# A change to a kernel

A Trainium2 kernel in raw Bass for eight cores. Each change is traced through the code before it is run; then its result is given, and at the end why.

## The inputs

From the reference program:

~~~python
D_MODEL = 1024
BATCH = 32
SEQ = 2048
DEPTH = 1
DEC_BATCH = 32
DEC_SEQ = 32
PAST_LEN = 4096
CHUNK = 64
D_MIX = D_MODEL
D_LRU = D_MIX // 2
D_CONV = D_MIX - D_LRU
LRU_HEADS = 8
LRU_HEAD_DIM = D_LRU // LRU_HEADS
LRU_CONV_W = 4
LRU_C = 8.0
CM_KERNEL = 31
D_FF = ((8 * D_MODEL // 3 + 127) // 128) * 128
N_MOD = 9
EPS = 1e-6
ADA_SCALE = 0.02
kernel_name = "hybrid_rglru_conformer_stream_step"
def setup_inputs(seed: int = 0) -> dict:
    key = jax.random.key(seed)
    ks = jax.random.split(key, 40)
    def nrm(k, shape, scale):
        return jax.random.normal(k, shape, jnp.float32) * scale
    def gain(k, shape):
        return 1.0 + 0.1 * jax.random.normal(k, shape, jnp.float32)
    u = jax.random.uniform(ks[21], (DEPTH, D_LRU), jnp.float32, minval=0.9, maxval=0.999)
    a_base = u ** (1.0 / LRU_C)
    lru_lambda = jnp.log(a_base) - jnp.log1p(-a_base)
    return {
        "x_prompt": nrm(ks[0], (BATCH, SEQ, D_MODEL), 1.0),
        "x_sample": nrm(ks[1], (DEC_BATCH, DEC_SEQ, D_MODEL), 1.0),
        "state_lru_h": nrm(ks[2], (DEPTH, DEC_BATCH, D_LRU), 0.5),
        "state_lru_conv": nrm(ks[3], (DEPTH, DEC_BATCH, LRU_CONV_W - 1, D_LRU), 1.0),
        "state_cm_conv": nrm(ks[4], (DEPTH, DEC_BATCH, CM_KERNEL - 1, D_CONV), 1.0),
        "c_prompt": nrm(ks[5], (BATCH, D_MODEL), 1.0),
        "c_sample": nrm(ks[6], (DEC_BATCH, D_MODEL), 1.0),
        "w_ada": nrm(ks[7], (DEPTH, D_MODEL, N_MOD * D_MODEL), ADA_SCALE),
        "b_ada": nrm(ks[8], (DEPTH, N_MOD * D_MODEL), 0.01),
        "ffn1_g": gain(ks[9], (DEPTH, D_MODEL)),
        "ffn1_wg": nrm(ks[10], (DEPTH, D_MODEL, D_FF), D_MODEL ** -0.5),
        "ffn1_wu": nrm(ks[11], (DEPTH, D_MODEL, D_FF), D_MODEL ** -0.5),
        "ffn1_wd": nrm(ks[12], (DEPTH, D_FF, D_MODEL), D_FF ** -0.5),
        "mix_g": gain(ks[13], (DEPTH, D_MODEL)),
        "w_in": nrm(ks[14], (DEPTH, D_MODEL, 2 * D_LRU + 2 * D_CONV), D_MODEL ** -0.5),
        "lru_conv_w": nrm(ks[15], (DEPTH, LRU_CONV_W, D_LRU), LRU_CONV_W ** -0.5),
        "lru_conv_b": nrm(ks[16], (DEPTH, D_LRU), 0.01),
        "lru_wa": nrm(ks[17], (DEPTH, LRU_HEADS, LRU_HEAD_DIM, LRU_HEAD_DIM), LRU_HEAD_DIM ** -0.5),
        "lru_ba": nrm(ks[18], (DEPTH, D_LRU), 0.01),
        "lru_wx": nrm(ks[19], (DEPTH, LRU_HEADS, LRU_HEAD_DIM, LRU_HEAD_DIM), LRU_HEAD_DIM ** -0.5),
        "lru_bx": nrm(ks[20], (DEPTH, D_LRU), 0.01),
        "lru_lambda": lru_lambda,
        "cm_dw_w": nrm(ks[22], (DEPTH, CM_KERNEL, D_CONV), CM_KERNEL ** -0.5),
        "cm_dw_b": nrm(ks[23], (DEPTH, D_CONV), 0.01),
        "cm_ln_g": gain(ks[24], (DEPTH, D_CONV)),
        "cm_ln_b": nrm(ks[25], (DEPTH, D_CONV), 0.01),
        "out_g_lru": gain(ks[26], (DEPTH, D_LRU)),
        "out_g_conv": gain(ks[27], (DEPTH, D_CONV)),
        "w_out": nrm(ks[28], (DEPTH, D_MIX, D_MODEL), D_MIX ** -0.5),
        "ffn2_g": gain(ks[29], (DEPTH, D_MODEL)),
        "ffn2_wg": nrm(ks[30], (DEPTH, D_MODEL, D_FF), D_MODEL ** -0.5),
        "ffn2_wu": nrm(ks[31], (DEPTH, D_MODEL, D_FF), D_MODEL ** -0.5),
        "ffn2_wd": nrm(ks[32], (DEPTH, D_FF, D_MODEL), D_FF ** -0.5),
        "final_g": gain(ks[33], (D_MODEL,)),
    }
~~~

## The kernel

This version passes the check below. Parts that the changes do not touch are left out, as marked.

~~~python
import contextlib
import numpy as np
import concourse.bass as bass
import concourse.mybir as mybir
from concourse.bass_utils import run_bass_kernel_spmd
F32 = mybir.dt.float32
BF16 = mybir.dt.bfloat16
AF = mybir.ActivationFunctionType
ALU = mybir.AluOpType
NCORES = 8
D = 1024
DFF = 2816
NJ = DFF // 128
DL = 512
SEQ = 2048
DSEQ = 32
NPT = 4 * SEQ
NST = 4 * DSEQ
NTOK = NPT + NST
NSEQ = 8
EPS = 1e-6
TINY = 1e-18
NT = 512
NTILE = 17
NRES = 14
NSLOT = 2 * NTILE - NRES
RING = 4
KINDS = [1, 0, 2, 4, 3, 5, 7, 6, 8]
SETS = dict(silu="silu_and_others", gelu="gelu_apprx_tanh_and_others", ln="natural_log_exp_and_others")
TAB = 9 * 8 + 3 * 8 + 8 + 4 * 44 + 4 * 16
def ntok(t):
    return NT if t < 15 else 384 if t == 15 else 256
def col0(t):
    return NT * t if t <= 15 else 8064
def segs(t):
    if t < 16:
        return [(min(t // 4, 3), 0, ntok(t), 0)]
    return [(3, 0, 128, 0)] + [(4 + i, 128 + 32 * i, 32, 1 + i) for i in range(4)]
def fresh(t):
    return t < 16 and t % 4 == 0
def ends(t):
    return t in (3, 7, 11, 16)
def cu_width(t):
    return 30 * len(segs(t)) + ntok(t)
def pass1(q):
    out = []
    for u in range(NJ):
        out.append(("gu", q, u))
        if q and u == 0:
            out.append(("xsplit", q - 1))
        if q and u == 1:
            out.append(("xstat", q - 1))
        if 3 <= u <= 17 and u % 2:
            out.append(("fs", q + 1, (u - 3) // 2))
        if 1 <= q <= 12 and u in (7, 13):
            out.append(("mods", 12 + 2 * (q - 1) + (u == 13)))
        if u == 19:
            out.append(("fsplit", q + 1))
        if u == 20:
            out.append(("fstat", q + 1))
    out += [("ln",), ("frs", q + 1)]
    if q == NRES - 1:
        out.append(("lrsf", 0))
    out += [("fh", q + 1, 0), ("fh", q + 1, 1)]
    for n in range(8):
        out.append(("dn", q, n))
        if n + 2 < 8:
            out.append(("fh", q + 1, n + 2))
    out.append(("silu",))
    return out
def slot(s):
    q = NRES + s
    tf = q + 1 if q + 1 < NTILE else None
    t = s if s < NTILE else None
    m0 = s - 1 if 0 <= s - 1 < NTILE else None
    m1 = s - 2 if 0 <= s - 2 < NTILE else None
    at = [[] for _ in range(NJ)]
    at[0].append(("xsplit", q - 1))
    at[1] += [("ln",), ("xstat", q - 1)]
    if m1 is not None:
        at[1].append(("l2", m1))
    at[1].append(("silu",))
    if q - 1 >= NTILE:
        at[2] += [("y", q - 1 - NTILE, k) for k in range(8)]
    if m1 is not None:
        at[3] += [("mtl", m1, c) for c in range(4)]
        at[4] += [("mtc", m1, c) for c in range(4)]
        for n in range(8):
            at[6 + n].append(("wo", m1, n))
            at[6 + n].append(("x2s", m1, n))
    if m0 is not None:
        for c in range(4):
            at[6 + 3 * c].insert(0, ("cn", m0, c))
            at[3 + 3 * c].append(("zc", m0, c))
            at[7 + 3 * c].append(("lnq", m0, c))
            at[13 + c].append(("yb", m0, c))
            at[14 + c].append(("g", m0, c))
    if tf is not None:
        for k in range(8):
            at[3 + 2 * k].append(("fs", tf, k))
        at[19].append(("fsplit", tf))
        at[20].append(("fstat", tf))
    if t is not None:
        for k in range(8):
            at[13 + k].append(("front", t, k))
    if m1 is not None:
        at[16].append(("x2split", m1))
        at[18].append(("x2stat", m1))
    if m0 is not None:
        at[18].append(("lns", m0))
        at[19].append(("lnv", m0))
    out = []
    for u in range(NJ):
        out.append(("gu", q, u))
# ... lines 115 to 120 left out
    if m1 is not None:
        out.append(("lx2", m1))
        h = [("h2", m1, k) for k in range(8)]
    if m0 is not None:
        out.append(("lln", m0))
    if s + 1 < NTILE:
        out.append(("lrsf", s + 1))
    M = m0 is not None
    beside = [[] for _ in range(9)]
    if M:
        beside[0] += [("asA", m0, 0), ("asA", m0, 1)]
    beside[0] += h[0:2]
    if M:
        beside[0] += [("asM", m0, 0)]
    beside[1] += h[2:4]
    if M:
        beside[1] += [("asB", m0, 0), ("asA", m0, 2), ("asM", m0, 1), ("asB", m0, 1), ("asA", m0, 3)]
    beside[2] += h[4:6]
    if M:
        beside[2] += [("b", m0, 0), ("asM", m0, 2), ("b", m0, 1), ("asB", m0, 2), ("asM", m0, 3), ("asB", m0, 3)]
    beside[3] += h[6:8]
    if M:
        beside[3] += [("lnm", m0, 0), ("lnm", m0, 1), ("b", m0, 2), ("scan", m0, 0), ("b", m0, 3), ("gelu",)]
        beside[4] += [("gel", m0, c) for c in range(4)]
        beside[4] += [("lo", m0, 0), ("scan", m0, 1), ("lnm", m0, 2), ("lnm", m0, 3), ("silu",)]
        beside[5] += [("csil", m0, 0), ("csil", m0, 1), ("csq", m0, 0), ("scan", m0, 2), ("lo", m0, 1)]
        beside[6] += [("csil", m0, 2), ("csq", m0, 1), ("lsq", m0, 0), ("scan", m0, 3), ("lo", m0, 2), ("csil", m0, 3)]
        beside[7] += [("csq", m0, 2), ("lsq", m0, 1), ("lo", m0, 3), ("csq", m0, 3), ("lsq", m0, 2)]
        beside[8] += [("lsq", m0, 3)]
    else:
        beside[3].append(("silu",))
    if t is not None:
        for c in range(4):
            beside[5 + c].insert(0, ("zl", t, c))
            beside[5 + c].append(("cv4", t, c))
    if M:
        beside[8].append(("lst", m0))
    for n in range(8):
        out += beside[n] + [("dn", q, n)]
    return out + beside[8]
ORDER = []
for _q in range(NRES):
    ORDER += pass1(_q)
for _s in range(NSLOT):
    ORDER += slot(_s)
ORDER += [("xsplit", 2 * NTILE - 1), ("ln",), ("xstat", 2 * NTILE - 1)]
ORDER += [("y", NTILE - 1, k) for k in range(8)]
BANK = {}
XW = {}
SQ = {}
AD = {}
HL = {}
_bn = [0] * 8
_hlb = []
def _bank(b, *key):
    BANK[key] = (b, _bn[b])
    _bn[b] += 1
def _square(key, k):
    SQ[key] = len(SQ)
    if k:
        AD[key] = len(AD)
XSTORE = {}
_xst = [0, 0, 0]
HEAD = [("mods", u) for u in range(8)] + [("fs", 0, k) for k in range(8)] + [("fsplit", 0), ("fstat", 0)]
HEAD += [("mods", u) for u in range(8, 12)]
for _st in HEAD + ORDER:
    _k, _a = _st[0], _st[1:]
    if _k == "mods":
        _bank(7, "mods", *_a)
    elif _k in ("zl", "zc"):
# ... lines 191 to 199 left out
    elif _k in ("fstat", "xstat", "x2stat"):
        _bank(4, _k, *_a)
    elif _k in ("lns", "lst"):
        _bank(6, _k, 0, *_a)
        _bank(7, _k, 1, *_a)
    if _k in ("fsplit", "xsplit", "x2split"):
# ... lines 206 to 210 left out
    if _k in ("wo", "front", "dn"):
        XW[_st] = len(XW)
    if _k == "dn" and _a[0] < NTILE:
        _i = XW[_st] % 3
        _xst[_i] += 1
        XSTORE[_a] = (_i, _xst[_i])
    if _k in ("fs", "dn", "x2s", "lnq", "csq", "lsq"):
        _square(_st, _a[1])
XWORDER = sorted(XW, key=XW.get)
HLORDER = sorted(HL, key=HL.get)
SPLITS = [k for k in HLORDER if k[0] not in ("lns", "lst")]
def hl_bank(key):
    if key[0] in ("lns", "lst"):
        return BANK[key[0], 1, key[1]]
    return BANK[key]
class Own:
    def __init__(self, eng, sem):
        self.eng, self.sem, self.n = eng, sem, 0
    def step(self, ins):
        ins.then_inc(self.sem, 1)
        self.n += 1
        return self.n
    def wait(self, v=None):
        self.eng.wait_ge(self.sem, self.n if v is None else v)
def build_program():
    nc = bass.Bass("TRN2", target_bir_lowering=False)
    es = contextlib.ExitStack()
    base = nc.sbuf_base + 31 & ~31
    def din(name, shape):
        return nc.dram_tensor(name, list(shape), F32, kind="ExternalInput").ap()
    def dout(name, shape):
        return nc.dram_tensor(name, list(shape), F32, kind="ExternalOutput").ap()
    def dint(name, shape, dt=F32):
        return nc.dram_tensor(name, list(shape), dt, kind="Internal").ap()
    def sem(name):
        return es.enter_context(nc.semaphore(name))
# ... lines 247 to 264 left out
    WB = [dint("wb%d" % i, [33, 128, 2112], BF16)[:, :, 0:2048] for i in (1, 2)]
# ... lines 266 to 269 left out
    PS = [es.enter_context(nc.psum_tensor("ps%d" % i, [128, 512], F32)) for i in range(8)]
    def sb(name, shape, dt, off):
        return nc.alloc_sbuf_tensor_at(name, list(shape), dt, offset=base + off)
    def size(shape, dt):
        return int(np.prod(shape[1:])) * (2 if dt == BF16 else 4)
    class Lay:
        def __init__(self, off):
            self.off = off
        def __call__(self, name, shape, dt):
            o = self.off
            self.off += (size(shape, dt) + 31) & ~31
            assert base + self.off <= nc.sbuf_usable_end, (name, self.off)
            return sb(name, shape, dt, o)
    OV = 90112 + 45056
# ... lines 284 to 286 left out
    L = Lay(0)
# ... lines 288 to 296 left out
    MT = sb("MT", [128, 8, NT], BF16, o)
    iy = L("iy", [128, 4, NT], F32)
    gl = L("gl", [128, 4, NT], F32)
    v = L("v", [128, 4, NT], F32)
    R = L("R", [128, 4, 540], BF16)
    LX = L("LX", [128, 516], F32)
    CU = L("CU", [128, 544], BF16)
    yb = L("yb", [128, NT], BF16)
    rsM = L("rsM", [128, NT], F32)
# ... lines 306 to 308 left out
    LCO = L("LCO", [128, 4, NSEQ, 3], F32)
    LHO = L("LHO", [128, 4, NSEQ], F32)
    assert L.off <= OV, L.off
    L = Lay(OV)
    hT = L("hT", [128, 8, NT], BF16)
    aT = L("aT", [128, NJ, NT], BF16)
    X = L("X", [128, 8, NT], F32)
    sg = [L("sg%d" % i, [128, NT], BF16) for i in range(2)]
    xw = [L("xw%d" % i, [128, NT], F32) for i in range(3)]
    S1 = L("S1", [128, NT], F32)
    o = L.off
    S2 = L("S2", [128, NT], F32)
# ... lines 321 to 324 left out
    rsB = L("rsB", [128, NT], F32)
    slab1 = sb("slab11", [128, 8, 256], BF16, o)
    rsA = L("rsA", [128, NT], F32)
# ... lines 328 to 331 left out
    MOD = L("MOD", [128, 9, 8, NSEQ], F32)
# ... lines 333 to 336 left out
    LXH = L("LXH", [128, 4, 15], F32)
    CUH = L("CUH", [128, 4, 150], BF16)
    zc = L("zc", [128, 32], F32)
    epsc = L("epsc", [128, 1], F32)
    onec = L("onec", [128, 1], F32)
    T = [tC, rsB]
# ... lines 343 to 347 left out
    def vs(c, i):
        return v5[:, c, i:i + 1]
# ... lines 350 to 369 left out
    s_g, s_u, s_sg, s_at, s_wd, s_dn, s_dne = [sem("s_" + n) for n in ("g", "u", "sg", "at", "wd", "dn", "dne")]
    s_sq, s_add, s_vs, s_hl = sem("s_sq"), sem("s_add"), sem("s_vs"), sem("s_hl")
    s_rsA, s_h, s_rsF, s_fr = sem("s_rsA"), sem("s_h"), sem("s_rsF"), sem("s_fr")
    s_rsC, s_tr, s_a, s_am, s_be, s_b, s_sc, s_hs = [sem("s_" + n) for n in ("rsC", "tr", "a", "am", "be", "b", "sc", "hs")]
    s_gl, s_lo, s_lm, s_ln, s_cs, s_cv, s_yb, s_ix = [sem("s_" + n) for n in ("gl", "lo", "lm", "ln", "cs", "cv", "yb", "ix")]
    s_mt, s_l2, s_fin, s_y, s_cmo = sem("s_mt"), sem("s_l2"), sem("s_fin"), sem("s_y"), sem("s_cmo")
    s_act, s_dve, s_pool = sem("s_act"), sem("s_dve"), sem("s_pool")
    def MODS(n):
        return 4 * n
    def hl_ready(e, key):
        if key[0] == "lns":
            e.wait_ge(s_vs, 3 * key[1] + 3)
            e.wait_ge(s_add, AD["lnq", key[1], 3] + 1)
        elif key[0] == "lst":
            e.wait_ge(s_add, AD["csq", key[1], 3] + 1)
            e.wait_ge(s_add, AD["lsq", key[1], 3] + 1)
        else:
            e.wait_ge(s_hl, 2 * SPLITS.index(key) + 2)
    def hl_free(e, key):
        if HL[key]:
            b, n = hl_bank(HLORDER[HL[key] - 1])
            e.wait_ge(s_full[b], n + 1)
    def xw_ready(e, st):
        e.wait_ge(d_xw[XW[st] % 3], 16 * (XW[st] // 3 + 1))
    def x1_stored(e, t, n):
        i, c = XSTORE[t, n]
        e.wait_ge(d_xst[i], 16 * c)
    block = es.enter_context(nc.Block())
    @block.tensor
    def _(e):
        def take(b, *key):
            n = BANK[key][1]
            if n:
                e.wait_ge(s_ev[b], n)
            return PS[b]
        def piece(q, p):
            P = 33 * (q - NRES) + p
            e.wait_ge(d_w[P % RING], 16 * (P // RING + 1))
            return ring[P % RING]
# ... lines 409 to 451 left out
        def mods(u):
            P = take(7, "mods", u)
# ... lines 454 to 467 left out
        def pair(key, t):
            nt = ntok(t)
            hl_ready(e, key)
            P = take(4, *key)
            e.matmul(P[:, 0:nt], lhsT=ones[:], rhs=hl[0][:, 0:nt], start=True, stop=False)
            e.matmul(P[:, 0:nt], lhsT=ones[:], rhs=hl[1][:, 0:nt], start=False, stop=True).then_inc(s_full[4], 1)
        def two(key):
            nt = ntok(key[1])
            hl_ready(e, key)
            for i in range(2):
                P = take(6 + i, key[0], i, key[1])
                e.matmul(P[:, 0:nt], lhsT=ones[:], rhs=hl[i][:, 0:nt], start=True, stop=True).then_inc(s_full[6 + i], 1)
        def zmm(b, name, i, t, c, col):
            nt = ntok(t)
            P = take(b, name, i, t, c)
            for k in range(8):
                ins = e.matmul(P[:, 0:nt], lhsT=Win[:, col, k, :], rhs=hTm[:, k, 0:nt], start=(k == 0), stop=(k == 7))
            ins.then_inc(s_full[b], 1)
        def cn(m, c):
            w = cu_width(m) - 30
            e.wait_ge(d_R[m % 2][c], 256 * (m // 2 + 1))
            P = take(6, "cn", m, c)
            for k in range(8):
                for g in range(4):
                    ins = e.matmul(P[32 * g:32 * g + 32, 0:w], lhsT=Wcv[:, 4 * c + g, k, :], rhs=R[:, g, 4 * k:4 * k + w],
                                   start=(k == 0), stop=(k == 7))
            ins.then_inc(s_full[6], 1)
        def wo(m, n):
            nt = ntok(m)
            if n == 0:
                e.wait_ge(s_mt, 8 * m + 8)
            P = take(4 + n % 2, "wo", m, n)
            for k in range(8):
                ins = e.matmul(P[:, 0:nt], lhsT=Wout[:, n, k, :], rhs=MT[:, k, 0:nt], start=(k == 0), stop=(k == 7))
            ins.then_inc(s_full[4 + n % 2], 1)
        e.wait_ge(s_cT, 1)
        e.wait_ge(s_con, 1)
        for st in HEAD + ORDER:
# ... lines 506 to 534 left out
            elif k == "g":
# ... lines 536 to 539 left out
                for i in range(2):
                    P = take(4 + i, "g", i, m, c)
# ... lines 542 to 544 left out
    def _(e):
        own = Own(e, s_act)
        def full(b, *key):
            e.wait_ge(s_full[b], BANK[key][1] + 1)
            return PS[b]
        def square(st, src, nt, S):
            if st[2] == 0:
                dst = S
            else:
                dst = sq[AD[st] % 2]
                if AD[st] >= 2:
                    e.wait_ge(s_add, AD[st] - 1)
            e.activation(out=dst[:, 0:nt], in_=src, func=AF.Square).then_inc(s_sq, 1)
        def split_done(key):
            e.wait_ge(s_hl, 2 * SPLITS.index(key) + 2)
        def root(dst, b, key, n, nt, done):
            P = full(b, *key)
            e.activation(out=dst[:, 0:nt], in_=P[:, 0:nt], func=AF.Ln, scale=1.0 / n, bias=epsc[:, 0:1]).then_inc(s_ev[b], 1)
            e.wait_ge(s_ev[b], BANK[key][1] + 1)
            e.activation(out=dst[:, 0:nt], in_=dst[:, 0:nt], func=AF.Exp, scale=-0.5).then_inc(done, 1)
# ... lines 565 to 570 left out
        own.step(e.activation(out=der[:, :, 2], in_=v5[:, :, 7], func=AF.Exp, scale=-1.0))
        own.wait()
        e.activation(out=der[:, :, 2], in_=der[:, :, 2], func=AF.Ln, bias=onec[:, 0:1]).then_inc(s_der, 1)
        for st in HEAD + [("ln",), ("frs", 0), ("silu",)] + ORDER:
# ... lines 575 to 591 left out
            elif k == "frs":
                t = a[0]
                if t:
                    e.wait_ge(s_h, 8 * t)
                if t >= 2:
                    e.wait_ge(d_row, 16 * (t - 1))
                root(rsA, 4, ("fstat", t), D, ntok(t), s_rsA)
            elif k == "lx2":
                m = a[0]
                e.wait_ge(s_h, 8 * (m + NTILE))
                if m == 0:
                    e.wait_ge(d_row, 16 * (NTILE - 1))
                elif m == 1:
                    e.wait_ge(d_row, 16 * NTILE)
                root(rsA, 4, ("x2stat", m), D, ntok(m), s_rsA)
            elif k == "dn":
                q, n = a
                t = q % NTILE
                nt, c0 = ntok(t), col0(t)
                e.wait_ge(s_dne, 8 * q + n + 1)
                if n == 0 and q:
                    split_done(("xstat", q - 1))
                if q < NTILE:
                    i = XW[st] % 3
                    square(st, xw[i][:, 0:nt], nt, S2)
                    e.dma_start(out=x1[:, n, c0:c0 + nt], in_=xw[i][:, 0:nt]).then_inc(d_xst[i], 16)
                else:
                    square(st, X[:, n, 0:nt], nt, S2)
            elif k == "x2s":
                m, n = a
                nt, c0 = ntok(m), col0(m)
                e.wait_ge(s_ev[4 + n % 2], BANK["wo", m, n][1] + 1)
                if n == 0:
                    e.wait_ge(s_add, AD["csq", m, 3] + 1)
                square(st, X[:, n, 0:nt], nt, S1)
                e.dma_start(out=x2[:, n, c0:c0 + nt], in_=X[:, n, 0:nt]).then_inc(d_x2[n], 16)
            elif k == "lln":
                m, nt = a[0], ntok(a[0])
                e.wait_ge(s_ev[7], BANK["lns", 1, m][1] + 1)
                own.step(e.activation(out=rsC[:, 0:nt], in_=rsC[:, 0:nt], func=AF.Ln, bias=epsc[:, 0:1]))
                own.wait()
                e.activation(out=rsC[:, 0:nt], in_=rsC[:, 0:nt], func=AF.Exp, scale=-0.5).then_inc(s_rsC, 1)
            elif k == "lrsf":
                t, nt = a[0], ntok(a[0])
# ... lines 636 to 679 left out
            elif k == "zl":
                t, c = a
                nt = ntok(t)
                P = full(4, "zl", 0, t, c)
# ... lines 684 to 691 left out
                P = full(5, "zl", 1, t, c)
# ... lines 693 to 695 left out
            elif k == "zc":
                m, c = a
                P = full(6, "zc", 0, m, c)
# ... lines 699 to 704 left out
            elif k == "cn":
                m, c = a
                P = full(6, "cn", m, c)
# ... lines 708 to 713 left out
            elif k == "yb":
                m, c = a
                e.wait_ge(s_cv, 4 * m + c + 1)
                if m or c:
                    b, n = BANK["g", 1, *((m, c - 1) if c else (m - 1, 3))]
                    e.wait_ge(s_full[b], n + 1)
                e.activation(out=yb[:, 0:ntok(m)], in_=iy[:, c, 0:ntok(m)], func=AF.Copy).then_inc(s_yb, 1)
            elif k == "g":
                m, c = a
                nt = ntok(m)
                P = full(4, "g", 0, m, c)
                if c == 0:
                    e.wait_ge(s_der, 4)
                    if m:
                        e.wait_ge(s_full[5], BANK["wo", m - 1, 7][1] + 1)
                e.activation(out=tr[:, c, 0:nt], in_=P[:, 0:nt], func=AF.Tanh, scale=0.5, bias=der[:, c, 0:1]).then_inc(s_ev[4], 1)
                P = full(5, "g", 1, m, c)
                e.activation(out=P[:, 0:nt], in_=P[:, 0:nt], func=AF.Tanh, scale=0.5, bias=der[:, c, 1:2]).then_inc(s_ix, 1)
            elif k == "xstat" and a[0] >= NTILE:
                t = a[0] - NTILE
                if t:
                    e.wait_ge(s_y, 8 * t)
                root(rsB, 4, st, D, ntok(t), s_fin)
            elif k == "l2":
                m, nt = a[0], ntok(a[0])
                root(rsM, 6, ("lst", 0, m), DL, nt, s_l2)
                root(rsC, 7, ("lst", 1, m), DL, nt, s_l2)
    @block.vector
    def _(e):
        own = Own(e, s_dve)
        def full(b, *key):
            e.wait_ge(s_full[b], BANK[key][1] + 1)
            return PS[b]
        def split(st, S, key, nt, last):
            e.wait_ge(s_add, AD[last] + 1)
            hl_free(e, key)
            i = 2 * SPLITS.index(key)
            e.tensor_copy(out=hl[0][:, 0:nt], in_=S[:, 0:nt]).then_inc(s_hl, 1)
            e.wait_ge(s_hl, i + 1)
            e.tensor_tensor(out=hl[1][:, 0:nt], in0=S[:, 0:nt], in1=hl[0][:, 0:nt], op=ALU.subtract).then_inc(s_hl, 1)
        def modulated(dst, src, rs, k, t, A, B, done):
            for (s, c0, n, h) in segs(t):
                ins = e.scalar_tensor_tensor(out=src[:, c0:c0 + n], in0=src[:, c0:c0 + n], scalar=MOD[:, A, k, s:s + 1],
                                             in1=rs[:, c0:c0 + n], op0=ALU.mult, op1=ALU.mult)
            own.step(ins)
            own.wait()
            for (s, c0, n, h) in segs(t):
                ins = e.tensor_scalar(out=dst[:, k, c0:c0 + n], in0=src[:, c0:c0 + n], scalar1=MOD[:, B, k, s:s + 1],
                                      scalar2=None, op0=ALU.add)
            ins.then_inc(done, 1)
        def mods(u):
            kd, qt = KINDS[u // 4], u % 4
            P = full(7, "mods", u)
            for c in range(2):
                C = 2 * qt + c
# ... lines 769 to 777 left out
        def mods_done(n):
            e.wait_ge(s_ev[7], 4 * n)
# ... lines 780 to 788 left out
        for i in range(2):
            own.step(e.tensor_scalar(out=der[:, :, i], in0=v5[:, :, 5 + i], scalar1=0.5, scalar2=None, op0=ALU.mult))
        own.wait()
        e.sem_inc(s_der, 1)
        e.wait_ge(d_cmh, 16)
        e.tensor_scalar(out=CUH[:, :, 30:150], in0=cmh[:], scalar1=2.0, scalar2=None, op0=ALU.mult).then_inc(s_der, 1)
        e.wait_ge(s_der, 3)
        e.tensor_scalar(out=der[:, :, 3], in0=der[:, :, 2], scalar1=-4.0, scalar2=None, op0=ALU.mult).then_inc(s_der, 1)
        for st in HEAD + [("fh", 0, c) for c in range(8)] + ORDER:
            k, a = st[0], st[1:]
            if k == "mods":
                mods(*a)
            elif k == "gu":
# ... lines 802 to 805 left out
                e.tensor_tensor(out=aT[:, u, 0:nt], in0=PS[2 * (u % 2) + 1][:, 0:nt], in1=sg[J % 2][:, 0:nt],
                                op=ALU.mult).then_inc(s_at, 1)
            elif k == "fsplit":
                split(st, S1, ("fstat", a[0]), ntok(a[0]), ("fs", a[0], 7))
            elif k == "xsplit":
                split(st, S2, ("xstat", a[0]), ntok(a[0] % NTILE), ("dn", a[0], 7))
            elif k == "x2split":
                split(st, S1, ("x2stat", a[0]), ntok(a[0]), ("x2s", a[0], 7))
            elif k == "fh":
# ... lines 815 to 821 left out
            elif k == "h2":
# ... lines 823 to 825 left out
                    e.wait_ge(s_u, NJ * (NTILE + m))
                    mods_done(8)
                e.wait_ge(d_x2[c], 16 * (m + 1))
                modulated(hT, X[:, c, :], rsA, c, m, 7, 6, s_h)
            elif k == "front":
                t, c = a
                if c == 0:
# ... lines 833 to 839 left out
            elif k == "dn":
                q, n = a
                t = q % NTILE
                P = PS[n % 4]
# ... lines 844 to 846 left out
                if n == 0:
                    mods_done(3 if q < NTILE else 9)
                if q >= NTILE:
                    e.wait_ge(s_h, 8 * (q + 1) if q + 1 < 2 * NTILE else 8 * q)
                for (s, c0, n_, h) in segs(t):
                    out = w[:, c0:c0 + n_] if q < NTILE else X[:, n, c0:c0 + n_]
                    ins = e.scalar_tensor_tensor(out=out, in0=P[:, c0:c0 + n_], scalar=MOD[:, 2 if q < NTILE else 8, n, s:s + 1],
                                                 in1=w[:, c0:c0 + n_], op0=ALU.mult, op1=ALU.add)
                ins.then_inc(s_dne, 1)
            elif k == "xstat" and a[0] < NTILE:
                t = a[0]
                P = full(4, *st)
                e.wait_ge(s_h, 8 * (t + 1))
                if t:
                    e.wait_ge(d_row, 16 * t)
                e.tensor_copy(out=rsA[0:1, 0:ntok(t)], in_=P[0:1, 0:ntok(t)]).then_inc(s_ev[4], 1)
            elif k == "lnv":
                m, nt = a[0], ntok(a[0])
                P = full(6, "lns", 0, m)
                e.tensor_scalar(out=rsM[:, 0:nt], in0=P[:, 0:nt], scalar1=1.0 / DL, scalar2=None, op0=ALU.mult).then_inc(s_ev[6], 1)
                e.wait_ge(s_ev[6], BANK["lns", 0, m][1] + 1)
                own.step(e.tensor_tensor(out=rsC[:, 0:nt], in0=rsM[:, 0:nt], in1=rsM[:, 0:nt], op=ALU.mult))
                own.wait()
                P = full(7, "lns", 1, m)
                e.scalar_tensor_tensor(out=rsC[:, 0:nt], in0=P[:, 0:nt], scalar=1.0 / DL, in1=rsC[:, 0:nt],
                                       op0=ALU.mult, op1=ALU.subtract).then_inc(s_ev[7], 1)
            elif k == "asM":
# ... lines 874 to 878 left out
                own.step(e.scalar_tensor_tensor(out=T[c % 2][:, 0:nt], in0=tr[:, c, 0:nt], scalar=-0.25, in1=tr[:, c, 0:nt],
                                                op0=ALU.mult, op1=ALU.mult))
                own.wait()
                e.tensor_scalar(out=T[c % 2][:, 0:nt], in0=T[c % 2][:, 0:nt], scalar1=0.25, scalar2=TINY,
                                op0=ALU.add, op1=ALU.max).then_inc(s_am, 1)
            elif k == "scan":
                m, c = a
# ... lines 886 to 897 left out
            elif k == "lnm":
                m, c = a
                nt = ntok(m)
                e.wait_ge(s_lm, 4 * m + c + 1)
                e.wait_ge(s_rsC, m + 1)
                e.tensor_tensor(out=v[:, c, 0:nt], in0=v[:, c, 0:nt], in1=rsC[:, 0:nt], op=ALU.mult).then_inc(s_ln, 1)
            elif k == "cv4":
                t, c = a
                e.wait_ge(s_ev[4], BANK["zl", 0, t, c][1] + 1)
                for (s, c0, n, h) in segs(t):
                    o = c0 + 3 * h
# ... lines 909 to 911 left out
                for i in range(4):
# ... lines 913 to 920 left out
                    if i < 3:
                        own.step(ins)
                        own.wait()
                ins.then_inc(s_cv, 1)
            elif k == "zc":
                m, c = a
                I = 4 * m + c
# ... lines 928 to 939 left out
                P = full(7, "zc", 1, m, c)
# ... lines 941 to 962 left out
            elif k == "g":
                m, c = a
                nt = ntok(m)
                P = PS[5]
# ... lines 967 to 984 left out
            elif k == "wo":
                m, n = a
                P = full(4 + n % 2, "wo", m, n)
# ... lines 988 to 1007 left out
    def _(e):
        def add(st, S, nt, out=None):
            e.wait_ge(s_sq, SQ[st] + 1)
            if AD[st]:
                e.wait_ge(s_add, AD[st])
            out = S if out is None else out
            e.tensor_tensor(out=out[:, 0:nt], in0=S[:, 0:nt], in1=sq[AD[st] % 2][:, 0:nt], op=ALU.add).then_inc(s_add, 1)
        def slab(u):
            kd, qt = KINDS[u // 4], u % 4
            if u < 11:
                sl, d = slab0[u], d_slab0[u]
            elif u == 11:
                sl, d = slab0[0], d_slab0[0]
                e.wait_ge(s_full[7], BANK["mods", 0][1] + 1)
            else:
                sl, d = slab1, d_slab1
                if u > 12:
                    e.wait_ge(s_full[7], BANK["mods", u - 1][1] + 1)
            e.dma_start(out=sl[:], in_=wad[kd, qt].rearrange("p (k n) -> p k n", k=8)).then_inc(d, 16)
        def cast(n):
            i, d = (n + 33) % 48, d_cast[n % 4]
            if n >= 4:
                e.wait_ge(d, 16 * (n // 4))
            if i < 22:
                dst, src = WB[1][i], wgu[1][i]
            elif i < 33:
                j = i - 22
                dst, src = WB[1][i], wdd[1][:, 2048 * j:2048 * j + 2048]
            elif i < 41:
                j = i - 33
                dst, src = winb[j], wind[:, 2048 * j:2048 * j + 2048]
            elif i < 45:
                j = i - 41
                dst, src = woutb[j], woutd[:, 2048 * j:2048 * j + 2048]
            elif i < 47:
                j = i - 45
                dst, src = wcvb[j], wcvd[:, 2048 * j:2048 * j + 2048]
            else:
                dst, src = wabb, wabd
            e.dma_start(out=dst, in_=src).then_inc(d, 16)
# ... lines 1048 to 1065 left out
        for st in ORDER:
# ... lines 1067 to 1073 left out
                if 1 <= q < 13 and u in (2, 8, 14, 18) and ncast < 48:
                    cast(ncast)
                    ncast += 1
            elif k in ("fs", "dn", "x2s") and a[1]:
                add(st, S2 if k == "dn" else S1, ntok(a[0] % NTILE))
            elif k == "lnq" and a[1]:
                m, c = a
                nt = ntok(m)
# ... lines 1082 to 1091 left out
                e.tensor_tensor(out=dst[:, 0:nt], in0=v[:, 0, 0:nt] if c == 1 else rsM[:, 0:nt], in1=v[:, c, 0:nt],
                                op=ALU.add).then_inc(s_vs, 1)
                add(st, S3, nt, hl[1] if c == 3 else None)
            elif k in ("csq", "lsq") and a[1]:
# ... lines 1096 to 1098 left out
            elif k == "b":
                m, c = a
                nt = ntok(m)
                e.wait_ge(s_be, 4 * m + c + 1)
                e.wait_ge(s_ev[5], BANK["g", 1, m, c][1] + 1)
                e.tensor_tensor(out=iy[:, c, 0:nt], in0=iy[:, c, 0:nt], in1=T[c % 2][:, 0:nt], op=ALU.mult).then_inc(s_b, 1)
            elif k == "lnm":
                m, c = a
                nt = ntok(m)
                e.wait_ge(s_rsC, m + 1)
                e.tensor_tensor(out=v[:, c, 0:nt], in0=v[:, c, 0:nt], in1=rsM[:, 0:nt], op=ALU.subtract).then_inc(s_lm, 1)
            elif k == "lo":
                m, c = a
                nt = ntok(m)
                e.wait_ge(s_hs, 4 * m + c + 1)
                e.wait_ge(s_gl, 4 * m + c + 1)
                e.tensor_tensor(out=tr[:, c, 0:nt], in0=tr[:, c, 0:nt], in1=gl[:, c, 0:nt], op=ALU.mult).then_inc(s_lo, 1)
    @block.sync
    def _(e):
        def loadX(t):
            nt, c0 = ntok(t), col0(t)
            if t:
                e.wait_ge(s_h, 8 * t)
            for c in range(8):
                e.dma_start(out=X[:, c, 0:nt], in_=xT[:, c, c0:c0 + nt]).then_inc(d_X[c // 4], 16)
        def load_xw(i):
            if i >= len(XWORDER):
                return
            if i >= 3:
                k, t, n = XWORDER[i - 3]
                if k == "dn" and t < NTILE:
                    e.wait_ge(s_sq, SQ[k, t, n] + 1)
                    x1_stored(e, t, n)
                elif k == "dn":
                    e.wait_ge(s_dne, 8 * t + n + 1)
# ... lines 1134 to 1166 left out
        def copy_w(i):
            if i < NJ:
                e.dma_start(out=WB[0][i], in_=Wgu1[:, i].rearrange("p a k n -> p (a k n)")).then_inc(d_copy, 16)
            else:
                j = i - NJ
                e.dma_start(out=WB[0][i], in_=Wd1[:, 16 * j:16 * j + 16].rearrange("p b n -> p (b n)")).then_inc(d_copy, 16)
        def load_rsF(t):
            nt, c0 = ntok(t), col0(t)
            e.wait_ge(d_row, 16 * (t + 1))
            if t:
                e.wait_ge(s_fr, 8 * t)
            else:
                e.wait_ge(s_u, NJ * NRES)
            e.dma_start(out=rsF[:, 0:nt], in_=rsd[0, c0:c0 + nt].partition_broadcast(128)).then_inc(d_rsF, 16)
# ... lines 1181 to 1188 left out
        for st in ORDER:
# ... lines 1190 to 1234 left out
            elif k == "xstat" and a[0] < NTILE:
# ... lines 1236 to 1238 left out
                e.wait_ge(s_ev[b], n + 1)
                e.dma_start(out=rsd[0:1, c0:c0 + nt], in_=rsA[0:1, 0:nt]).then_inc(d_row, 16)
            elif k == "y":
                t, c = a
                nt, c0 = ntok(t), col0(t)
                e.wait_ge(s_y, 8 * t + c + 1)
                e.dma_start(out=yT[:, c, c0:c0 + nt], in_=X[:, c, 0:nt]).then_inc(d_y[c], 16)
            elif k == "zc":
                m, c = a
                w = cu_width(m) - 2
                b, n = BANK["zc", 1, m, c]
# ... lines 1250 to 1256 left out
                if ends(m):
# ... lines 1258 to 1261 left out
                    e.dma_start(out=o_cm[:, c, s:s + nh, :], in_=cmo[:, 0:nh, :]).then_inc(d_cmo, 16)
        e.wait_ge(s_cv, 4 * NTILE)
        e.wait_ge(s_hs, 4 * NTILE)
        e.dma_start(out=o_lc, in_=LCO[:].rearrange("p c s r -> p (c s r)")).then_inc(d_fin, 16)
# ... lines 1266 to 1274 left out
    def gu(g, u):
        a = np.stack([f(g)[0].reshape(8, 128, NJ, 128), f(u)[0].reshape(8, 128, NJ, 128)])
        return np.ascontiguousarray(a.transpose(3, 2, 0, 1, 4)).reshape(NJ, 128, 2048)
    def down(w):
        return np.ascontiguousarray(f(w)[0].reshape(NJ, 128, 8, 128).transpose(1, 2, 0, 3)).reshape(128, 8 * NJ * 128)
    def chan(a):
        r = a.shape[0]
        return np.ascontiguousarray(a.reshape(r, 4, 128).transpose(2, 1, 0)).reshape(128, 4 * r)
    def chan8(a):
        r = a.shape[0]
        return np.ascontiguousarray(a.reshape(r, 8, 128).transpose(2, 0, 1)).reshape(128, 8 * r)
# ... lines 1286 to 1318 left out
    cs = f(inp['c_sample'])
# ... lines 1320 to 1328 left out
        cv = np.concatenate([cp[s], cs[s]], axis=0)
# ... lines 1330 to 1332 left out
def kernel(**inputs):
# ... lines 1334 to 1336 left out
    R = res.results
    def back(r, name, n):
        return r[name].reshape(128, 4, NSEQ, n).transpose(2, 3, 1, 0).reshape(NSEQ, n, DL)
# ... lines 1340 to 1350 left out
~~~

## The check

Each version is built for the chip and then run in the instruction-level simulator with its race detector on. The run must end, and the outputs must be finite and agree with the reference within bounds. A version can fail by a data race, a semaphore race, a deadlock, NaN or inf, wrong values, a read of memory that it has not written, or a refusal by the build. The simulator fills memory that was never written with NaN and refuses most reads of bytes that still belong to an earlier tile.

## Change 1, to the kernel above

~~~diff
--- before.py
+++ after.py
@@ -63,7 +63,7 @@
         out.append(("lrsf", 0))
     out += [("fh", q + 1, 0), ("fh", q + 1, 1)]
     for n in range(8):
-        out.append(("dn", q, n))
+        out += [("dn", q, n), ("dq", q, n)]
         if n + 2 < 8:
             out.append(("fh", q + 1, n + 2))
     out.append(("silu",))
@@ -74,27 +74,51 @@
     t = s if s < NTILE else None
     m0 = s - 1 if 0 <= s - 1 < NTILE else None
     m1 = s - 2 if 0 <= s - 2 < NTILE else None
+    F = q - 1 >= NTILE
     at = [[] for _ in range(NJ)]
+    if m1 is not None:
+        at[0] += [("csq", m1, 0), ("csq", m1, 1), ("lsq", m1, 0), ("lsq", m1, 1)]
     at[0].append(("xsplit", q - 1))
-    at[1] += [("ln",), ("xstat", q - 1)]
+    at[1].append(("xstat", q - 1))
     if m1 is not None:
-        at[1].append(("l2", m1))
-    at[1].append(("silu",))
-    if q - 1 >= NTILE:
-        at[2] += [("y", q - 1 - NTILE, k) for k in range(8)]
+        at[1] += [("csq", m1, 2), ("lsq", m1, 2), ("csq", m1, 3), ("lsq", m1, 3)]
+        at[2].append(("lst", m1))
+    if F or m1 is not None:
+        at[2].append(("ln",))
+        if F:
+            at[2].append(("fin", q - 1 - NTILE))
+        if m1 is not None:
+            at[2].append(("l2", m1))
+        at[2].append(("silu",))
+    if F:
+        Y = [("y", q - 1 - NTILE, k) for k in range(8)]
+        for u, a, b in ((2, 0, 3), (4, 3, 5), (5, 5, 8)):
+            at[u] += Y[a:b]
     if m1 is not None:
-        at[3] += [("mtl", m1, c) for c in range(4)]
-        at[4] += [("mtc", m1, c) for c in range(4)]
+        at[3] += [("mtl", m1, c) for c in range(4)] + [("mtc", m1, c) for c in range(4)]
         for n in range(8):
-            at[6 + n].append(("wo", m1, n))
-            at[6 + n].append(("x2s", m1, n))
+            at[6 + n] += [("wo", m1, n), ("x2s", m1, n)]
+        at[16].append(("x2split", m1))
+        at[18].insert(0, ("x2stat", m1))
     if m0 is not None:
         for c in range(4):
-            at[6 + 3 * c].insert(0, ("cn", m0, c))
-            at[3 + 3 * c].append(("zc", m0, c))
-            at[7 + 3 * c].append(("lnq", m0, c))
+            u = (0, 3, 7, 9)[c]
+            at[u].append(("zl", m0, c))
+            at[u if u != 3 else 4].append(("cv4", m0, c))
+            if c:
+                at[2 + 3 * c].append(("cn", m0, c - 1))
+                at[3 + 3 * c].append(("lnq", m0, c - 1))
+                at[2 + 3 * c].append(("zc", m0, c))
+                at[3 + 3 * c].append(("rc", m0, c))
+        at[1].append(("zc", m0, 0))
+        at[2].append(("rc", m0, 0))
+        at[14].append(("cn", m0, 3))
+        at[17].append(("lnq", m0, 3))
+        for c in range(4):
             at[13 + c].append(("yb", m0, c))
             at[14 + c].append(("g", m0, c))
+        at[19].append(("lns", m0))
+        at[20].append(("lnv", m0))
     if tf is not None:
         for k in range(8):
             at[3 + 2 * k].append(("fs", tf, k))
@@ -102,13 +126,7 @@
         at[20].append(("fstat", tf))
     if t is not None:
         for k in range(8):
-            at[13 + k].append(("front", t, k))
-    if m1 is not None:
-        at[16].append(("x2split", m1))
-        at[18].append(("x2stat", m1))
-    if m0 is not None:
-        at[18].append(("lns", m0))
-        at[19].append(("lnv", m0))
+            at[12 + k].append(("front", t, k))
     out = []
     for u in range(NJ):
         out.append(("gu", q, u))
@@ -121,49 +139,37 @@
     if m1 is not None:
         out.append(("lx2", m1))
         h = [("h2", m1, k) for k in range(8)]
+    hb = [("hb",) + x[1:] for x in h if x[0] == "h2"]
+    lr = [("lrsf", s + 1)] if s + 1 < NTILE else []
+    beside = [[] for _ in range(9)]
+    for n in range(4):
+        beside[n] += h[2 * n:2 * n + 2]
     if m0 is not None:
-        out.append(("lln", m0))
-    if s + 1 < NTILE:
-        out.append(("lrsf", s + 1))
-    M = m0 is not None
-    beside = [[] for _ in range(9)]
-    if M:
-        beside[0] += [("asA", m0, 0), ("asA", m0, 1)]
-    beside[0] += h[0:2]
-    if M:
-        beside[0] += [("asM", m0, 0)]
-    beside[1] += h[2:4]
-    if M:
-        beside[1] += [("asB", m0, 0), ("asA", m0, 2), ("asM", m0, 1), ("asB", m0, 1), ("asA", m0, 3)]
-    beside[2] += h[4:6]
-    if M:
-        beside[2] += [("b", m0, 0), ("asM", m0, 2), ("b", m0, 1), ("asB", m0, 2), ("asM", m0, 3), ("asB", m0, 3)]
-    beside[3] += h[6:8]
-    if M:
-        beside[3] += [("lnm", m0, 0), ("lnm", m0, 1), ("b", m0, 2), ("scan", m0, 0), ("b", m0, 3), ("gelu",)]
-        beside[4] += [("gel", m0, c) for c in range(4)]
-        beside[4] += [("lo", m0, 0), ("scan", m0, 1), ("lnm", m0, 2), ("lnm", m0, 3), ("silu",)]
-        beside[5] += [("csil", m0, 0), ("csil", m0, 1), ("csq", m0, 0), ("scan", m0, 2), ("lo", m0, 1)]
-        beside[6] += [("csil", m0, 2), ("csq", m0, 1), ("lsq", m0, 0), ("scan", m0, 3), ("lo", m0, 2), ("csil", m0, 3)]
-        beside[7] += [("csq", m0, 2), ("lsq", m0, 1), ("lo", m0, 3), ("csq", m0, 3), ("lsq", m0, 2)]
-        beside[8] += [("lsq", m0, 3)]
+        beside[0] += [("asA", m0, 0), ("asA", m0, 1), ("lln", m0), ("asM", m0, 0)] + hb[0:1]
+        beside[1] += [("asB", m0, 0), ("asA", m0, 2), ("asM", m0, 1)] + hb[1:3] + [("b", m0, 0), ("asB", m0, 1), ("asA", m0, 3)]
+        beside[2] += [("asM", m0, 2), ("b", m0, 1), ("asB", m0, 2)] + hb[3:5] + [("asM", m0, 3), ("asB", m0, 3)]
+        beside[3] += [("scan", m0, 0), ("b", m0, 2)] + hb[5:7] + lr + [("gelu",), ("b", m0, 3)]
+        beside[4] += [("lnm", m0, 0), ("lnm", m0, 1)] + [("gel", m0, c) for c in range(4)]
+        beside[4] += hb[7:] + [("lo", m0, 0), ("scan", m0, 1), ("silu",)]
+        beside[5] += [("csil", m0, 0), ("csil", m0, 1), ("lo", m0, 1), ("lnm", m0, 2), ("scan", m0, 2)]
+        beside[6] += [("csil", m0, 2), ("lo", m0, 2), ("lnm", m0, 3), ("scan", m0, 3)]
+        beside[7] += [("csil", m0, 3), ("lo", m0, 3)]
     else:
-        beside[3].append(("silu",))
-    if t is not None:
-        for c in range(4):
-            beside[5 + c].insert(0, ("zl", t, c))
-            beside[5 + c].append(("cv4", t, c))
-    if M:
-        beside[8].append(("lst", m0))
+        for n in range(4):
+            beside[n] += hb[2 * n:2 * n + 2]
+        beside[3] += lr + [("silu",)]
     for n in range(8):
-        out += beside[n] + [("dn", q, n)]
-    return out + beside[8]
+        out += beside[n]
+        if n:
+            out.append(("dq", q, n - 1))
+        out.append(("dn", q, n))
+    return out + [("dq", q, 7)]
 ORDER = []
 for _q in range(NRES):
     ORDER += pass1(_q)
 for _s in range(NSLOT):
     ORDER += slot(_s)
-ORDER += [("xsplit", 2 * NTILE - 1), ("ln",), ("xstat", 2 * NTILE - 1)]
+ORDER += [("xsplit", 2 * NTILE - 1), ("ln",), ("xstat", 2 * NTILE - 1), ("fin", NTILE - 1)]
 ORDER += [("y", NTILE - 1, k) for k in range(8)]
 BANK = {}
 XW = {}
@@ -214,7 +220,7 @@
         _i = XW[_st] % 3
         _xst[_i] += 1
         XSTORE[_a] = (_i, _xst[_i])
-    if _k in ("fs", "dn", "x2s", "lnq", "csq", "lsq"):
+    if _k in ("fs", "dq", "x2s", "lnq", "csq", "lsq"):
         _square(_st, _a[1])
 XWORDER = sorted(XW, key=XW.get)
 HLORDER = sorted(HL, key=HL.get)
@@ -371,7 +377,7 @@
     s_sq, s_add, s_vs, s_hl = sem("s_sq"), sem("s_add"), sem("s_vs"), sem("s_hl")
     s_rsA, s_h, s_rsF, s_fr = sem("s_rsA"), sem("s_h"), sem("s_rsF"), sem("s_fr")
     s_rsC, s_tr, s_a, s_am, s_be, s_b, s_sc, s_hs = [sem("s_" + n) for n in ("rsC", "tr", "a", "am", "be", "b", "sc", "hs")]
-    s_gl, s_lo, s_lm, s_ln, s_cs, s_cv, s_yb, s_ix = [sem("s_" + n) for n in ("gl", "lo", "lm", "ln", "cs", "cv", "yb", "ix")]
+    s_gl, s_lo, s_hm, s_ln, s_cs, s_cv, s_yb, s_ix = [sem("s_" + n) for n in ("gl", "lo", "hm", "ln", "cs", "cv", "yb", "ix")]
     s_mt, s_l2, s_fin, s_y, s_cmo = sem("s_mt"), sem("s_l2"), sem("s_fin"), sem("s_y"), sem("s_cmo")
     s_act, s_dve, s_pool = sem("s_act"), sem("s_dve"), sem("s_pool")
     def MODS(n):
@@ -604,7 +610,7 @@
                 elif m == 1:
                     e.wait_ge(d_row, 16 * NTILE)
                 root(rsA, 4, ("x2stat", m), D, ntok(m), s_rsA)
-            elif k == "dn":
+            elif k == "dq":
                 q, n = a
                 t = q % NTILE
                 nt, c0 = ntok(t), col0(t)
@@ -612,7 +618,7 @@
                 if n == 0 and q:
                     split_done(("xstat", q - 1))
                 if q < NTILE:
-                    i = XW[st] % 3
+                    i = XW["dn", q, n] % 3
                     square(st, xw[i][:, 0:nt], nt, S2)
                     e.dma_start(out=x1[:, n, c0:c0 + nt], in_=xw[i][:, 0:nt]).then_inc(d_xst[i], 16)
                 else:
@@ -729,11 +735,18 @@
                 e.activation(out=tr[:, c, 0:nt], in_=P[:, 0:nt], func=AF.Tanh, scale=0.5, bias=der[:, c, 0:1]).then_inc(s_ev[4], 1)
                 P = full(5, "g", 1, m, c)
                 e.activation(out=P[:, 0:nt], in_=P[:, 0:nt], func=AF.Tanh, scale=0.5, bias=der[:, c, 1:2]).then_inc(s_ix, 1)
-            elif k == "xstat" and a[0] >= NTILE:
-                t = a[0] - NTILE
+            elif k == "hb":
+                m, c = a
+                e.wait_ge(s_hm, 8 * m + c + 1)
+                for (s, c0, n, h) in segs(m):
+                    ins = e.activation(out=hT[:, c, c0:c0 + n], in_=X[:, c, c0:c0 + n], func=AF.Identity,
+                                       bias=MOD[:, 6, c, s:s + 1])
+                ins.then_inc(s_h, 1)
+            elif k == "fin":
+                t = a[0]
                 if t:
                     e.wait_ge(s_y, 8 * t)
-                root(rsB, 4, st, D, ntok(t), s_fin)
+                root(rsB, 4, ("xstat", t + NTILE), D, ntok(t), s_fin)
             elif k == "l2":
                 m, nt = a[0], ntok(a[0])
                 root(rsM, 6, ("lst", 0, m), DL, nt, s_l2)
@@ -808,7 +821,7 @@
             elif k == "fsplit":
                 split(st, S1, ("fstat", a[0]), ntok(a[0]), ("fs", a[0], 7))
             elif k == "xsplit":
-                split(st, S2, ("xstat", a[0]), ntok(a[0] % NTILE), ("dn", a[0], 7))
+                split(st, S2, ("xstat", a[0]), ntok(a[0] % NTILE), ("dq", a[0], 7))
             elif k == "x2split":
                 split(st, S1, ("x2stat", a[0]), ntok(a[0]), ("x2s", a[0], 7))
             elif k == "fh":
@@ -826,7 +839,10 @@
                     e.wait_ge(s_u, NJ * (NTILE + m))
                     mods_done(8)
                 e.wait_ge(d_x2[c], 16 * (m + 1))
-                modulated(hT, X[:, c, :], rsA, c, m, 7, 6, s_h)
+                for (s, c0, n, h) in segs(m):
+                    ins = e.scalar_tensor_tensor(out=X[:, c, c0:c0 + n], in0=X[:, c, c0:c0 + n], scalar=MOD[:, 7, c, s:s + 1],
+                                                 in1=rsA[:, c0:c0 + n], op0=ALU.mult, op1=ALU.mult)
+                ins.then_inc(s_hm, 1)
             elif k == "front":
                 t, c = a
                 if c == 0:
@@ -847,7 +863,7 @@
                 if n == 0:
                     mods_done(3 if q < NTILE else 9)
                 if q >= NTILE:
-                    e.wait_ge(s_h, 8 * (q + 1) if q + 1 < 2 * NTILE else 8 * q)
+                    e.wait_ge(s_h, 8 * (q + 1) + n + 1 if q + 1 < 2 * NTILE else 8 * (q + 1))
                 for (s, c0, n_, h) in segs(t):
                     out = w[:, c0:c0 + n_] if q < NTILE else X[:, n, c0:c0 + n_]
                     ins = e.scalar_tensor_tensor(out=out, in0=P[:, c0:c0 + n_], scalar=MOD[:, 2 if q < NTILE else 8, n, s:s + 1],
@@ -898,8 +914,10 @@
             elif k == "lnm":
                 m, c = a
                 nt = ntok(m)
-                e.wait_ge(s_lm, 4 * m + c + 1)
-                e.wait_ge(s_rsC, m + 1)
+                if c == 0:
+                    e.wait_ge(s_rsC, m + 1)
+                own.step(e.tensor_tensor(out=v[:, c, 0:nt], in0=v[:, c, 0:nt], in1=rsM[:, 0:nt], op=ALU.subtract))
+                own.wait()
                 e.tensor_tensor(out=v[:, c, 0:nt], in0=v[:, c, 0:nt], in1=rsC[:, 0:nt], op=ALU.mult).then_inc(s_ln, 1)
             elif k == "cv4":
                 t, c = a
@@ -1074,8 +1092,8 @@
                 if 1 <= q < 13 and u in (2, 8, 14, 18) and ncast < 48:
                     cast(ncast)
                     ncast += 1
-            elif k in ("fs", "dn", "x2s") and a[1]:
-                add(st, S2 if k == "dn" else S1, ntok(a[0] % NTILE))
+            elif k in ("fs", "dq", "x2s") and a[1]:
+                add(st, S2 if k == "dq" else S1, ntok(a[0] % NTILE))
             elif k == "lnq" and a[1]:
                 m, c = a
                 nt = ntok(m)
@@ -1102,11 +1120,6 @@
                 e.wait_ge(s_be, 4 * m + c + 1)
                 e.wait_ge(s_ev[5], BANK["g", 1, m, c][1] + 1)
                 e.tensor_tensor(out=iy[:, c, 0:nt], in0=iy[:, c, 0:nt], in1=T[c % 2][:, 0:nt], op=ALU.mult).then_inc(s_b, 1)
-            elif k == "lnm":
-                m, c = a
-                nt = ntok(m)
-                e.wait_ge(s_rsC, m + 1)
-                e.tensor_tensor(out=v[:, c, 0:nt], in0=v[:, c, 0:nt], in1=rsM[:, 0:nt], op=ALU.subtract).then_inc(s_lm, 1)
             elif k == "lo":
                 m, c = a
                 nt = ntok(m)
@@ -1127,7 +1140,7 @@
             if i >= 3:
                 k, t, n = XWORDER[i - 3]
                 if k == "dn" and t < NTILE:
-                    e.wait_ge(s_sq, SQ[k, t, n] + 1)
+                    e.wait_ge(s_sq, SQ["dq", t, n] + 1)
                     x1_stored(e, t, n)
                 elif k == "dn":
                     e.wait_ge(s_dne, 8 * t + n + 1)
@@ -1243,7 +1256,7 @@
                 nt, c0 = ntok(t), col0(t)
                 e.wait_ge(s_y, 8 * t + c + 1)
                 e.dma_start(out=yT[:, c, c0:c0 + nt], in_=X[:, c, 0:nt]).then_inc(d_y[c], 16)
-            elif k == "zc":
+            elif k == "rc":
                 m, c = a
                 w = cu_width(m) - 2
                 b, n = BANK["zc", 1, m, c]
~~~

### Trace

1. The diff, hunk by hunk.
 - `pass1`: a step `("dq", q, n)` follows each `dn`.
 - `slot`, first half: `csq`, `lsq`, `lst` and `l2` of m1 move to units 0 to 2 of the next slot. `fin` splits off from `xstat`. `y` is spread over units 2, 4 and 5. `zl` and `cv4` now serve m0 at units 0, 3, 7, 9 (`cv4` 1 at 4). `zc`, `cn` and `lnq` shift, `rc` is new, and `front` starts at unit 12.
 - `slot`, second half: a new `beside`, with `hb` from `h2`; `lrsf` goes to beside[3].
 - `_square` and the uses of AD and SQ: `dn` becomes `dq`.
 - Semaphores: `s_lm` goes, `s_hm` comes.
 - ScalarE: `dq`, `hb` (X to hT) and `fin` (rsB, bank 4).
 - VectorE: `h2` scales X in place; `dn` waits on a new s_h value; `lnm` does both operations.
 - GpSimd: `dq` adds; `lnm` is removed.
 - Sync: `load_xw` waits on `SQ["dq", t, n]`; the R transfer runs at `rc`.

2. `hb`. The writer of X is `h2`, `ins.then_inc(s_hm, 1)`, eight increments per m. The reader waits `e.wait_ge(s_hm, 8 * m + c + 1)`: m=0, c=0 waits 1; m=8, c=3 waits 68; m=16, c=7 waits 136, the total. Only the last segment of an `h2` increments. VectorE's queue is strict FIFO, and each segment is on the same engine with the same shape rules as the old helper, so the increment of the last one stands for all. The operands are legal: X fp32 in SBUF, hT bf16 in SBUF, and a [128,1] bias from MOD.

3. Can `hb` overwrite hT while TensorE still reads the previous tile? `h2` at c=0 waits `e.wait_ge(s_u, NJ * (NTILE + m))`, and every `hb` waits on an `h2` after that. Tile m's MLP is q = 17+m, so the value covers all units of q-1. MOD row 6 is also covered: `mods_done(8)` includes KINDS[7] = 6 before `h2` signals ScalarE.

4. s_h now has two incrementing engines. `fh` on VectorE gives 8·17 = 136 for tiles 0 to 16, and `hb` gives the rest. Could an `hb` increment stand in for a missing `fh`? Before the first `hb`, ScalarE runs `lx2` for m=0, which waits `s_h, 8 * (m + NTILE)` = 136. All `fh` increments have landed by then, so the two groups are ordered.

5. `dn` against X. For q ≥ 17 the slot has m1 = s-2 = q+1-17, so `hb(m1, n)` brings s_h to 8(q+1)+n+1. That is exactly the wait in `dn`. q=17, n=0 waits 145. q=32, n=7 waits 272. q=33 waits 8·34 = 272, which is the final total. Before `dn` n the list holds `hb` 0; 1,2; 3,4; 5,6; 7 in beside[0..4], so n = 0..7 each find theirs earlier. With m0 absent (s=18) they come in pairs. No forward wait arises.

6. rsA after `h2`. `lx2` waits for all `hb` of the previous m, hence all `h2`. `xstat` 16 writes rsA in slot 3 after `h2` of m=0 in slot 2; its own s_h wait is only 136. However slot 3's `gu` steps need s_h of tile 17 on TensorE, and VectorE's `aT` product consumes that `gu` result before it reaches `xstat` at unit 1. That chain contains the completed `hb`, and so the `h2` reads.

7. `dq`. `e.wait_ge(s_dne, 8 * q + n + 1)` is met by the `dn` that precedes it. AD is numbered in list order, and ScalarE and GpSimd both walk that order. `sq[AD[st] % 2]` with the wait s_add ≥ AD-1 frees the slot used two adds earlier. `xsplit` uses `("dq", a[0], 7)`. `load_xw` waits for `dq(t, n)`, which lies beyond beside[n+1]; nothing printed in beside[n+1] needs a Sync transfer issued after `dn(t, n)`. The body of `load_xw` and its call point are partly left out.

8. `csq` and `lsq` across the slot edge. They run on m1 after `csil` and `lo` of the previous slot. tr's bytes are rewritten through MT by `mtl` and `mtc` at unit 3 and v by `cn` from unit 5, both later. S1 is next taken by `x2s` n=0 at unit 6, which waits `AD["csq", m, 3] + 1`; `fs` exists only for s ≤ 1 while m1 needs s ≥ 2. For hl: `xsplit` and `xstat` precede the third and fourth `csq`/`lsq` in the list, then `lst`. The HL numbering and the `hl_free` of csq/lsq are left out.

9. Banks 4 and 5 in a late slot: `zl` 0 (unit 0), `xstat` (1), `fin` evacuates (2), `zl` 1 (3), `wo` 0 (6), `zl` 2 (7), `zl` 3 (9), `wo` 7 (13), `g` (14 to 17), `x2stat` (18), evacuated at `lx2`. If `fin` came after `zl` 1, TensorE would hang on `s_ev[4]`; it comes before. Where `xstat` belongs to q-1 < 17, VectorE evacuates at unit 1. The final list also has `fin` before `y`.

10. Banks 6 and 7: `zc` 0 (1), `lst` and `l2` (2), `zc` 1 after `cn` 0 (5), `zc` 2 after `cn` 1 (8), `zc` 3 after `cn` 2 (11), `cn` 3 (14), `lns` (19), `lnv` (20). Each evacuation precedes the next take. In slot 1 `lns` precedes `fsplit` at unit 19, so hl passes on in order.

11. Does the fourth `lnq` at 17 hang GpSimd if it must wait for `x2stat` at 18? `x2stat` needs `x2split` (16), the adds of `x2s` (13) and bank 4 freed by ScalarE's `g` 3. ScalarE's own `lnq` square needs only adds two back. Nothing there needs GpSimd past `lnq` 3, so the wait resolves.

12. R, CU and hTm. `rc` 0,1,2,3 is at 2, 6, 9, 12 and `cn` 0..3 at 5, 8, 11, 14. Each `rc(c)` follows `cn(c-1)`, and each `zc(c+1)` follows `rc(c)`. The waits in `rc` and VectorE `zc` are left out. `zl` now reads hTm a slot later, its last read at unit 9; `zc` 3 reads at 11 and `front` overwrites from 12. The Trainium skill's TensorE page says MATMULs complete in program order, so a `front` wait on the last `zc` would also cover `zl`. The wait lines themselves are left out.

13. `lnm`. The subtraction and the product are separated by `own.step` and `own.wait`, which the VectorE page's warning about same-engine read-after-write requires. rsM is VectorE's own, waited through `s_ev[6]` in `lnv`. rsC comes through `s_rsC` at c=0, and later chunks follow in FIFO. `l2` rewrites rsM and rsC on ScalarE after `csil`, which follows s_ln. The removed s_lm increments had their only printed wait in the old `lnm`, also removed.

14. rsB. `fin` overwrites T[1] at unit 2. The last `b` use in the previous slot leads through scan and `lo` to `lsq` 3 on ScalarE at unit 1, before `fin`. `y` reads rsB at units 2 to 5, and asM writes T[1] later on the same VectorE, behind the `own.wait` in `lnv` at unit 20. The scratch target of ScalarE's `zc` is left out.

15. Weighing. No printed line yields a fault. The riskiest new access is ScalarE's `hb` reading X and writing hT while VectorE's `dn` later overwrites X. It is closed by the s_hm wait and by `e.wait_ge(s_h, 8 * (q + 1) + n + 1 ...)`. The remaining risk is a race behind the moved `zl`, `zc` and `csq` where lines are left out. The forecast is a pass.

Verdict before the run: it passes the check (chance of passing: 74 in 100).

### Result

The version passed the check.

## Why change 1 passed

A near version deadlocked:

~~~text
DeadlockException: Deadlock detected!
simulate(): machine quiescent with 5 timeline(s) still parked — deadlock:
  Core 0: PE waits for ACT, ACT waits for PE.
  Core 0: PE is stuck at I-11062 (EventSemaphore, just before kernel.py:548): s_ev4 (Sem205) is 51 and must be >= 52. ACT I-29924 (Activation, kernel.py:735) would add 1, but comes 1 instruction after I-29923, where ACT is stuck; 220 more instructions would add to it.
  Core 0: ACT is stuck at I-29923 (EventSemaphore, just before kernel.py:735): s_full4 (Sem201) is 52 and must be >= 53. PE I-11063 (Matmult, kernel.py:548) would add 1, but comes 1 instruction after I-11062, where PE is stuck; 219 more instructions would add to it.
[cut]
~~~

From that version to this one:

~~~diff
--- before.py
+++ after.py
@@ -99,6 +99,6 @@
         for n in range(8):
             at[6 + n] += [("wo", m1, n), ("x2s", m1, n)]
-        at[15].append(("x2split", m1))
-        at[16].append(("x2stat", m1))
+        at[16].append(("x2split", m1))
+        at[18].insert(0, ("x2stat", m1))
     if m0 is not None:
         for c in range(4):
@@ -114,10 +114,10 @@
         at[2].append(("rc", m0, 0))
         at[14].append(("cn", m0, 3))
-        at[16].append(("lnq", m0, 3))
+        at[17].append(("lnq", m0, 3))
         for c in range(4):
             at[13 + c].append(("yb", m0, c))
             at[14 + c].append(("g", m0, c))
-        at[18].append(("lns", m0))
-        at[19].append(("lnv", m0))
+        at[19].append(("lns", m0))
+        at[20].append(("lnv", m0))
     if tf is not None:
         for k in range(8):
~~~

The place most easily broken is PSUM bank 4 in a slot that has both m0 and m1. `_bank` numbers its uses in list order, TensorE's `take` waits on `s_ev[4]` for every earlier use to be evacuated, and `x2stat` is evacuated only by `root(rsA, 4, ("x2stat", m), ...)` at `lx2`, which follows all the `gu` units. So after `x2stat` no bank 4 user may come before `lx2`. That rule comes from the code.

The passing version keeps it: `at[18].insert(0, ("x2stat", m1))` follows `at[14 + c].append(("g", m0, c))`, whose last is at unit 17.

The near version had `at[16].append(("x2stat", m1))`, ahead of `g` 2 in the same unit. Bank 4 uses counted from the lists: 1 in HEAD, 27 in the fourteen `pass1` calls, 2 in slot 0, 10 in slot 1. Slot 2 adds `zl` (4), `xstat`, `wo` (4), `g` 0 and `g` 1, making 51, so `x2stat` is the 52nd and `g` 2 the 53rd.

The message agrees: `s_full4` is 52, `s_ev4` is 51. PE needs 52 before filling for `g` 2, and ACT, stuck before its `g` Tanh, needs fill 53, while the missing evacuation lies behind it at `lx2`. The message does not name `x2stat`; the count does. It says nothing about the moves of `lnq`, `lns` and `lnv`.

The trace in hindsight. Step 9 decided it: "`g` (14 to 17), `x2stat` (18), evacuated at `lx2`" is the needed order, and step 11 repeats that bank 4 is "freed by ScalarE's `g` 3". Step 9 spelled out the hang only for `fin`, and step 15 ranked `hb` as riskiest instead.

One slip: step 1 has "`csq`, `lsq`, `lst` and `l2` of m1 move to units 0 to 2 of the next slot". `l2` was already in that slot, at unit 1, and moves to unit 2.

Steps 6 (`gu`), 8, 12, 13 (`csil`) and 14 (`scan`, `y`) lean partly on left-out lines. The pass settles their doubts for the simulator and its race detector: the moved `zl`, `zc` and `csq` show no reported race. No chip run is shown.

To carry over. When steps that share a PSUM bank are moved in one issue list, find where each use is evacuated: a use whose evacuation comes late on ScalarE must stand after every other user of that bank that ScalarE serves before that point.
